# A change to a kernel

A Trainium2 kernel in raw Bass. Each change is traced through the code before it is run; then its result is given, and at the end why.

## The inputs

From the reference program:

~~~python
D_MODEL = 1024
BATCH = 1
SEQ = 128
DEPTH = 2
DEC_BATCH = 1
DEC_SEQ = 256
PAST_LEN = 128
GRID_W = 64
HEAD_DIM = 64
A_HEADS = 6
A_WIDTH = A_HEADS * HEAD_DIM
LORA_W = 64
LORA_A = 64
LORA_G = 128
N_DIR = 2
DECAY_SCALE = 0.606531
B_Q_HEADS = 6
B_KV_HEADS = 2
B_WIDTH = B_Q_HEADS * HEAD_DIM
KV_WIDTH = B_KV_HEADS * HEAD_DIM
ROPE_THETA = 10000.0
Q_BLOCK = 128
POOL_WINDOWS = (2, 4, 8, 16)
C_GROUPS = 4
C_GROUP_W = 64
C_WIDTH = C_GROUPS * C_GROUP_W
MIX_WIDTH = A_WIDTH + B_WIDTH + C_WIDTH
IN_SPLITS = (A_WIDTH, A_WIDTH, A_WIDTH, N_DIR * LORA_W, N_DIR * LORA_A, LORA_G,
             B_WIDTH, KV_WIDTH, KV_WIDTH, C_WIDTH)
IN_COLS = sum(IN_SPLITS)
N_GROUPS = 4
EXP_PER_GROUP = 4
N_EXPERTS = N_GROUPS * EXP_PER_GROUP
TOP_K_INNER = 2
D_EXPERT = 256
ALPHA = (2 * DEPTH) ** 0.25
BETA = (8 * DEPTH) ** -0.25
LN_EPS = 1e-5
GN_EPS = 64e-5
QK_EPS = 1e-6
kernel_name = "hybrid_rwkv7_gqa_pool_hmoe_diffusion_step"
F32 = jnp.float32
~~~

The reference program's inputs, by name, type and shape:

~~~text
x_prompt: float32 [1, 128, 1024]
x_sample: float32 [1, 256, 1024]
state_rwkv: float32 [1, 2, 2, 6, 64, 64]
cache_k: float32 [1, 2, 128, 2, 64]
cache_v: float32 [1, 2, 128, 2, 64]
c: float32 [1, 1024]
c_ctx: float32 [1024]
w_in: float32 [2, 1024, 2432]
w_out: float32 [2, 1024, 1024]
w_mod: float32 [2, 1024, 6144]
b_mod: float32 [2, 6144]
ln1_g: float32 [2, 1024]
ln1_b: float32 [2, 1024]
ln2_g: float32 [2, 1024]
ln2_b: float32 [2, 1024]
rw_w0: float32 [2, 2, 384]
rw_w2: float32 [2, 2, 64, 384]
rw_a0: float32 [2, 2, 384]
rw_a2: float32 [2, 2, 64, 384]
rw_g2: float32 [2, 128, 384]
rw_kk: float32 [2, 384]
rw_ka: float32 [2, 384]
rw_rk: float32 [2, 6, 64]
rw_gn_g: float32 [2, 384]
rw_gn_b: float32 [2, 384]
q_norm: float32 [2, 64]
k_norm: float32 [2, 64]
pool_w: float32 [2, 4, 64, 64]
pool_scale: float32 [2, 256]
rt_grp_w: float32 [2, 1024, 4]
rt_grp_b: float32 [2, 4]
rt_exp_w: float32 [2, 1024, 16]
rt_exp_b: float32 [2, 16]
moe_w1: float32 [2, 16, 1024, 256]
moe_w3: float32 [2, 16, 1024, 256]
moe_w2: float32 [2, 16, 256, 1024]
~~~

## The kernel

This version passes the check below. Parts that the changes do not touch are left out, as marked.

~~~python
from contextlib import ExitStack
import numpy as np
import concourse.bass as bass
from concourse import mybir
ALU = mybir.AluOpType
ACT = mybir.ActivationFunctionType
AX = mybir.AxisListType
F32 = mybir.dt.float32
U8 = mybir.dt.uint8
P = 128
DEPTH = 2
D = 1024
KT = D // P
SEQ, DEC = 128, 256
T = SEQ + DEC
NT = T // P
GRID_W = 64
HD = 64
AH = 6
NJ = AH // 2
# ... lines 21 to 26 left out
ALPHA = (2 * DEPTH) ** 0.25
# ... lines 28 to 34 left out
SLOT = 4096
IN_COLS = ((1536, 512), (2048, 384), (768, 384), (1152, 384), (0, 384), (384, 384))
OUT_TILES = (3, 3, 2)
N_MOD = 12
# ... lines 39 to 47 stand in the diff
PLACE = {item: n for n, item in enumerate(ORDER)}
N_PAR_DMAS = 19
CTILE = 32
FRONT = 19 + 12 + 4 + NJ + NJ
# ... lines 52 to 55 left out
def landed_value(n):
    return sum(16 * item_dmas(ORDER[m]) for m in range(n % RING, n + 1, RING))
def constants():
    f = np.float32
    ident = np.eye(P, dtype=f)
    ones_d = np.full((P, P), 1.0 / D, f)
    head_ones = np.kron(np.eye(2), np.ones((HD, HD))).astype(f)
# ... lines 63 to 77 left out
    def band(length):
        out = np.zeros((4, length, length), f)
        tt = np.arange(length)
        for g, w in enumerate(POOL_WINDOWS):
            lo, hi = np.clip(tt - w // 2, 0, length), np.clip(tt + w // 2, 0, length)
# ... lines 83 to 88 left out
    s, tt = np.arange(P)[:, None], np.arange(P)[None, :]
# ... lines 90 to 103 left out
def build(nc, a, out):
    y_prompt, y_sample, new_state, new_k, new_v = out
    with ExitStack() as ctx:
        def sb(name, shape, dt=F32):
            return ctx.enter_context(nc.sbuf_tensor(name, shape, dt))
        def sem(name):
            return ctx.enter_context(nc.semaphore(name))
        bank = [ctx.enter_context(nc.psum_tensor(f"bank{i}", [P, 512], F32)) for i in range(8)]
        n_mats = a["mats"].shape[1]
        cst = sb("cst", [P, n_mats])
# ... lines 114 to 117 left out
        ident, ones_d, head_ones, rot = const(P), const(P), const(P), const(P)
        rope_cos, rope_sin = const(DEC), const(DEC)
# ... lines 120 to 123 left out
        lev = sb("lev", [P, LEVELS, 3, P], U8)
        ones_row = sb("ones_row", [1, P])
        eps = sb("eps", [P, 3])
        h = sb("h", [P, KT, T])
        u = sb("u", [P, KT, T])
        mixed = u
        ring = sb("ring", [P, RING, SLOT])
        par = sb("par", [P, DEPTH, NPAR])
# ... lines 132 to 137 stand in the diff
        lora_a2 = sb("lora_a2", [P, NJ * P])
        lora_g2 = sb("lora_g2", [P, NJ * P])
        pool_w = sb("pool_w", [P, 2, HD])
        route_w = sb("route_w", [P, KT, 20])
        route_b = sb("route_b", [1, 20])
# ... lines 143 to 149 stand in the diff
            n = int(np.prod(shape))
            v = region[:, off[0]:off[0] + n]
            off[0] += n
            assert off[0] <= REGION, off[0]
            if len(shape) == 2:
                v = v.rearrange("p (a b) -> p a b", a=shape[0])
            if len(shape) == 3:
                v = v.rearrange("p (a b c) -> p a b c", a=shape[0], b=shape[1])
            return v
        r_t = view(NJ, T)
# ... lines 160 to 164 left out
        lo_g = view(T)
        v_tok = view(NT, NJ * P)
# ... lines 167 to 174 left out
        scaled = view(4, NJ, 2 * P)
        tok_m = view(2, NJ, 2 * P)
        lmasks = view(3, 4, P)
# ... lines 178 to 184 stand in the diff
        off[0] = shared
        k_t = view(NJ, T)
        lo_w = view(T)
        lo_a = view(T)
        qk = view(4, T)
# ... lines 190 to 192 left out
        vp = view(NT, T)
        ckt = view(P)
        kh_out = view(P)
        stat = view(3, 18)
        pool_d = view(2, T)
        bands = view(4 * SEQ + 8 * DEC)
# ... lines 199 to 201 left out
        prob = qk_s[:, 0:2, :]
# ... lines 203 to 240 left out
        khead_mm, rot_mm, ckt_mm = sem("khead_mm"), sem("rot_mm"), sem("ckt_mm")
# ... lines 242 to 247 left out
        modt_mm = sem("modt_mm")
# ... lines 249 to 252 left out
        head_cp, cond_up, front_cp = sem("head_cp"), sem("cond_up"), sem("front_cp")
        kh_cp, ckt_cp, prob_up, pt_cp, o_cp = sem("kh_cp"), sem("ckt_cp"), sem("prob_up"), sem("pt_cp"), sem("o_cp")
# ... lines 255 to 258 left out
        modr_cp, modt_cp = sem("modr_cp"), sem("modt_cp")
# ... lines 260 to 263 left out
        set_up, mod_up, u_up = sem("set_up"), sem("mod_up"), sem("u_up")
        qk_sq, kk_sq, qk_up, qkr_up, max_up, pn_up = (sem("qk_sq"), sem("kk_sq"), sem("qk_up"), sem("qkr_up"),
                                                      sem("max_up"), sem("pn_up"))
        rot_up = sem("rot_up")
# ... lines 268 to 276 left out
        def tc(t):
            return slice(t * P, (t + 1) * P)
        def both(m):
# ... lines 280 to 285 stand in the diff
            return bank[b][:, :].rearrange("p (q n) -> p q n", q=4)
        XL = 2 * NJ * (LEVELS - 2) + NJ
        def xi(l, s, k, j, which):
            base = (l * 3 + s) * XL
            if k < LEVELS - 1:
                return base + (k - 1) * 2 * NJ + 2 * j + which + 1
            return base + (LEVELS - 2) * 2 * NJ + j + 1
        def used(n):
            kind, l, i = ORDER[n]
            if kind == "mod":
                return mod_mm, N_MOD * l + i + 1
# ... lines 297 to 303 left out
        def skip(eng, jn, per_job):
            for s, per in per_job:
                eng.wait_ge(s, per * jn)
                eng.sem_inc(s, per)
        block = ctx.enter_context(nc.Block())
        @block.sync
        def _(sp):
            def item(n, first_expert=None):
# ... lines 312 to 317 left out
                def halves(dst, src):
                    k = dst.shape[1] // 2
                    sp.dma_start(dst[:, 0:k], src[:, 0:k]).then_inc(landed, 16)
                    sp.dma_start(dst[:, k:2 * k], src[:, k:2 * k]).then_inc(landed, 16)
# ... lines 322 to 324 left out
                elif kind == "in" and i == 0:
                    lo, n_cols = IN_COLS[0]
                    dst = w.rearrange("p (c n) -> p c n", c=KT)
                    src = a["w_in"][l].rearrange("(c p) n -> p c n", p=P)[:, :, lo:lo + n_cols]
                    for hq in range(GRP * KVH):
                        to = P * (hq % GRP) + HD * (hq // GRP)
                        sp.dma_start(dst[:, :, to:to + HD], src[:, :, hq * HD:(hq + 1) * HD]).then_inc(landed, 16)
                    sp.dma_start(dst[:, :, T:n_cols], src[:, :, T:n_cols]).then_inc(landed, 16)
                elif kind == "in":
                    lo, n_cols = IN_COLS[i]
                    halves(w[:, 0:KT * n_cols].rearrange("p (c n) -> p c n", c=KT),
                           a["w_in"][l].rearrange("(c p) n -> p c n", p=P)[:, :, lo:lo + n_cols])
                elif kind == "out":
                    lo = P * sum(OUT_TILES[:i])
                    n_cols = P * OUT_TILES[i]
                    dst = w[:, 0:KT * n_cols].rearrange("p (c n) -> p c n", c=KT)
                    src = a["w_out"][l][:, lo:lo + n_cols]
                    sp.dma_start(dst[:, 0:NJ], src[0:NJ * P].rearrange("(c p) n -> p c n", p=P)).then_inc(landed, 16)
                    for g in range(KVH):
                        lo_r = NJ * P + g * GRP * HD
                        sp.dma_start(dst[g * HD:(g + 1) * HD, NJ:2 * NJ],
                                     src[lo_r:lo_r + GRP * HD].rearrange("(c p) n -> p c n", p=HD)).then_inc(landed, 16)
                    sp.dma_start(dst[:, 2 * NJ:KT],
                                 src[2 * NJ * P:D].rearrange("(c p) n -> p c n", p=P)).then_inc(landed, 16)
# ... lines 349 to 366 left out
            while n < len(ORDER):
# ... lines 368 to 380 left out
                with sp.Else():
                    for m in range(JOB_ITEMS):
                        slot = slot_in[(n + m) % RING]
                        sp.wait_ge(slot, landed_value(n + m - RING))
                        sp.sem_inc(slot, landed_value(n + m) - landed_value(n + m - RING))
                n += JOB_ITEMS
        @block.gpsimd
        def _(pool):
            pool.dma_start(level, a["level"]).then_inc(level_in, 16)
            for l in range(DEPTH):
# ... lines 391 to 407 left out
                for d in range(2):
                    for e in range(2):
                        src = a["state_rwkv"][0, l, d].rearrange("(j e) v k -> e v j k", e=2)[e]
                        pool.dma_start(state_nat[e * HD:(e + 1) * HD, :, d, e * HD:(e + 1) * HD], src).then_inc(small_in, 16)
                pool.wait_ge(u_up, 2 * KT * l + KT)
                pool.dma_start(bands, a["bands"]).then_inc(bands_in, 16)
                pool.wait_ge(front_cp, FRONT * l + 5)
                pool.dma_start(new_v[0, l].rearrange("t h c -> t (h c)"), vp[:, 0, 0:P]).then_inc(v_out, 16)
                pool.wait_ge(kh_cp, l + 1)
                pool.dma_start(new_k[0, l].rearrange("t h c -> t (h c)"), kh_out).then_inc(k_out, 16)
                for s in range(3):
# ... lines 419 to 426 left out
                    for m in (x_m, xt_m):
                        for j in range(NJ):
                            if s > 0 and m is xt_m:
                                pool.wait_ge(sa_mm, NJ * (n - 1) + j + 1)
                            pool.tensor_copy(m[:, j], ident.unsqueeze(1).broadcast_to([P, 4, P])).then_inc(x_init, 1)
                pool.wait_ge(so_cp, 2 * (l + 1))
                for d in range(2):
                    for e in range(2):
                        dst = new_state[0, l, d].rearrange("(j e) v k -> e v j k", e=2)[e]
                        pool.dma_start(dst, state_out[e * HD:(e + 1) * HD, :, d, e * HD:(e + 1) * HD]).then_inc(s_out, 16)
# ... lines 437 to 445 left out
        def _(pe):
# ... lines 447 to 450 left out
            def attention(l):
                def unit(i):
                    return i // AH, i % AH
                def scores(i):
# ... lines 455 to 469 stand in the diff
                    n = 18 * l + i
                    pe.wait_ge(pn_up, n + 1)
                    if i >= 2:
                        pe.wait_ge(pt_cp, n - 1)
                    for c in range(1 if t == 0 else 3):
                        last = pe.transpose(bank[2 + i % 2][:, tc(c)], prob[:, i % 2, tc(c)], ident)
                    last.then_inc(pt_mm, 1)
                def outs(i):
# ... lines 478 to 481 left out
                    dst = bank[4 + t][g * HD:(g + 1) * HD, tc(j)]
                    if t == 0:
                        values = [vp[:, 0, g * HD:(g + 1) * HD]]
                    else:
                        values = [vp[:, 1, g * HD:(g + 1) * HD], vp[:, 2, g * HD:(g + 1) * HD],
                                  ctx_v[:, g * HD:(g + 1) * HD]]
                    for c, vals in enumerate(values):
# ... lines 489 to 498 stand in the diff
                        outs(i - 2)
            def pooling(l):
                pe.wait_ge(o_cp, 3 * l + 3)
                pe.wait_ge(bands_in, 16 * (l + 1))
                for c in range(2):
                    for g in range(2):
                        dst = bank[6 + c][g * HD:(g + 1) * HD, :]
                        src = slice(P + (2 * c + g) * HD, P + (2 * c + g + 1) * HD)
                        pe.matmul(dst[:, 0:P], vp[:, 0, src], band_p[:, 2 * c + g, :], start=True, stop=True)
                        for k in range(2):
                            last = pe.matmul(dst[:, P:T], vp[:, 1 + k, src], band_s[:, 2 * (2 * c + g) + k, :],
                                             start=(k == 0), stop=(k == 1))
                    last.then_inc(pool_mm, 1)
                for c in range(2):
                    pe.wait_ge(pool_cp, 2 * l + c + 1)
                    for g in range(2):
                        rows_g = slice(g * HD, (g + 1) * HD)
# ... lines 516 to 518 left out
            def rwkv_step(l, s):
# ... lines 520 to 581 left out
                if l + 1 < DEPTH:
                    pe.wait_ge(modt_cp, N_MOD * (l + 1) + 4 * (s + 1))
# ... lines 584 to 621 left out
                def outputs(j):
# ... lines 623 to 627 left out
                    for d in range(2):
# ... lines 629 to 631 left out
                        for e in range(2):
# ... lines 633 to 635 left out
                            pe.matmul(bank[b][rows_e, tc(d)], v_tok[:, t, j * P + e * HD:j * P + (e + 1) * HD],
                                      masks_of[j][:, 2, 2 * d + e, :], start=False, stop=True, skip_group_check=True)
                        dst = bank[b][:, tc(2 + d)]
                        pe.matmul(dst, tok_m[:, 1, j, tc(d)], v_tok[:, t, tc(j)], start=True, stop=False,
# ... lines 640 to 653 left out
                if s == 0:
                    pe.wait_ge(state_up, NJ * n + NJ)
                    for d2 in range(2):
                        for q in range(3):
# ... lines 658 to 679 stand in the diff
                    pe.wait_ge(ready, per(c))
                    last = pe.matmul(bank[4 + which][:, 0:T], ones_d, src[:, c, :], start=(c == 0), stop=(c == KT - 1))
                last.then_inc(ln_mm, 1)
            pe.wait_ge(cst_in, 16)
            pe.wait_ge(par_in, 16 * N_PAR_DMAS)
            for l in range(DEPTH):
                pe.transpose(bank[l][:, 0:n_par(l)], rows[0:n_par(l), l, :],
                             ident[0:n_par(l), 0:n_par(l)]).then_inc(head_mm, 1)
            pe.wait_ge(x_in_s, 16 * NT)
            for t in range(NT):
                for half in range(2):
                    for q in range(4):
                        last = pe.transpose(bank[2 + 2 * t + half][:, tc(q)], x_in[:, t, tc(4 * half + q)], ident)
                    last.then_inc(head_mm, 1)
            for l in range(DEPTH):
# ... lines 695 to 702 stand in the diff
                n_front = [0]
# ... lines 704 to 709 stand in the diff
                    return bank[b]
                for c in range(KT):
                    pe.wait_ge(u_up, 2 * KT * l + c + 1)
                for i in range(len(IN_COLS)):
# ... lines 714 to 719 stand in the diff
                                last_c = pe.matmul(dst[:, 0:n_cols], u[:, c, tc(m)], w[:, c, :],
                                                   start=(c == 0), stop=(c == KT - 1))
                            else:
# ... lines 723 to 728 stand in the diff
                            dst = front_bank()
                            pe.matmul(dst[:, 0:T], head_ones, qk_s[:, m, :], start=True, stop=True).then_inc(front_mm, 1)
                        pe.wait_ge(small_in, 16 * SMALL * (l + 1))
                        pe.transpose(bank[7][:, 0:P], ctx_k[:, :], ident).then_inc(ckt_mm, 1)
                    if i == 3:
                        pe.wait_ge(qk_up, l + 1)
                        pe.wait_ge(ckt_cp, l + 1)
                        pe.transpose(bank[7][:, 0:P], qk[:, 3, 0:P], ident).then_inc(khead_mm, 1)
                    if i >= 4:
                        if i == 4:
                            pe.wait_ge(kh_cp, l + 1)
                        else:
                            pe.wait_ge(rot_up, 2 * l + 1)
                        for m in range(2):
                            last_c = pe.matmul(bank[7][:, m * DEC:(m + 1) * DEC], rot, qk[:, 2 * (i - 4) + m, P:T],
# ... lines 744 to 750 stand in the diff
                            pe.matmul(dst[:, 0:T], w2[d * HD:(d + 1) * HD, tc(j)], lo[d * HD:(d + 1) * HD, :],
                                      start=True, stop=True).then_inc(front_mm, 1)
                pe.wait_ge(kk_sq, l + 1)
# ... lines 754 to 756 left out
                for j in range(NJ):
                    dst = front_bank()
                    for t in range(NT):
                        last = pe.transpose(dst[:, tc(t)], v_tok[:, t, tc(j)], ident)
                    last.then_inc(front_mm, 1)
                pe.wait_ge(front_cp, FRONT * (l + 1))
# ... lines 763 to 773 left out
                for j in range(NJ):
                    pe.matmul(bank[3 + j][:, 0:T], lora_g2[:, tc(j)], lo_g, start=True, stop=True).then_inc(g_mm, 1)
# ... lines 776 to 910 left out
        def _(act):
            def copy(dst, src):
                return act.activation(dst, src, ACT.Copy)
            def row(at_row, n, src, cols=P, to=0, layers=DEPTH):
                act.dma_start(rows[at_row:at_row + n, 0:layers, to:to + cols],
                              src.rearrange("l (a b) -> a l b", b=cols)).then_inc(par_in, 16)
            act.dma_start(cst[:, :], a["mats"]).then_inc(cst_in, 16)
            for s, name in enumerate(("c_ctx", "c")):
                src = a[name].rearrange("(k p) -> k p", p=P) if s == 0 else a[name][0].rearrange("(k p) -> k p", p=P)
                act.dma_start(rows[COND + KT * s:COND + KT * (s + 1), 0, :], src).then_inc(par_in, 16)
# ... lines 921 to 931 left out
            for at_row, name in ((QN, "q_norm"), (KN, "k_norm")):
                for e in range(2):
                    row(at_row, 1, a[name], HD, e * HD)
            for t in range(NT):
                src = a["x_prompt"][0] if t == 0 else a["x_sample"][0, (t - 1) * P:t * P]
                act.dma_start(x_in[:, t, :], src).then_inc(x_in_s, 16)
            for l in range(DEPTH):
                act.wait_ge(head_mm, l + 1)
                copy(par[:, l, 0:n_par(l)], bank[l][:, 0:n_par(l)]).then_inc(head_cp, 1)
            act.wait_ge(head_cp, 1)
            for k in range(KT):
                both_conds = par[:, 0, COND:COND + 2 * KT].rearrange("p (s k) -> p k s", s=2)[:, k, :].unsqueeze(1).broadcast_to([P, CTILE // 2, 2])
                last = act.activation(cond[:, k, :].rearrange("p (r s) -> p r s", s=2), both_conds, ACT.Silu)
            last.then_inc(cond_up, 1)
            for g in range(2 * NT):
                t, half = g // 2, g % 2
# ... lines 948 to 994 stand in the diff
                            n += 1
                for j in range(NJ):
                    act.activation(y_t[:, j, :], arrived(n), ACT.Sqrt).then_inc(front_cp, 1)
                    n += 1
                for j in range(NJ):
                    copy(v_t[:, j, :], arrived(n)).then_inc(front_cp, 1)
                    n += 1
            def attention(l):
                def width(i):
                    return P if i < AH else T
                def exps(i):
                    n = 18 * l + i
# ... lines 1007 to 1013 stand in the diff
                    n = 18 * l + i
                    act.wait_ge(pt_mm, n + 1)
                    if i >= 2:
                        act.wait_ge(o_mm, n - 1)
                    copy(prob_t[:, i % 2, 0:width(i)], bank[2 + i % 2][:, 0:width(i)]).then_inc(pt_cp, 1)
                def heads(t):
                    act.wait_ge(o_mm, 18 * l + AH * (t + 1))
                    copy(mixed[:, NJ:2 * NJ, tc(t)],
# ... lines 1022 to 1037 left out
            def rwkv_step(l, s):
# ... lines 1039 to 1056 left out
                for k in range(1, LEVELS):
# ... lines 1058 to 1062 left out
                    for j in range(NJ):
                        act.wait_ge(t_mm, (n * (LEVELS - 1) + k - 1) * NJ + j + 1)
                        copy(t_m[:, j], bank4(j)).then_inc(t_cp, 1)
# ... lines 1066 to 1068 left out
                for j in range(NJ):
                    act.wait_ge(rhs_mm, NJ * n + j + 1)
                    copy(r_s, bank[6][:, 0:2 * P]).then_inc(rhs_cp, 1)
                    act.wait_ge(sa_mm, NJ * n + j + 1)
                    copy(sa_s, bank[7][:, 0:2 * P]).then_inc(sa_cp, 1)
# ... lines 1074 to 1089 left out
            for l in range(DEPTH):
                front(l)
                attention(l)
                for c in range(2):
                    act.wait_ge(pool_mm, 2 * l + c + 1)
                    copy(pool_d[:, c, :], bank[6 + c][:, 0:T]).then_inc(pool_cp, 1)
                for c in range(2):
                    act.wait_ge(poolw_mm, 2 * l + c + 1)
                    act.activation(mixed[:, 2 * NJ + c, :], bank[6 + c][:, 0:T], ACT.Copy,
                                   scale=par[:, l, PSC + c:PSC + c + 1]).then_inc(poolw_cp, 1)
                act.wait_ge(rates_up, 2 * NJ * (l + 1))
                act.activation(edge, centre, ACT.Exp, scale=-DECAY).then_inc(edge_up, 1)
# ... lines 1102 to 1109 left out
                for j in range(NJ):
                    act.wait_ge(gn_mm, 2 * NJ * l + NJ + j + 1)
                    act.activation(gn_r[:, j, :], bank[j][:, 0:T], ACT.Sqrt, bias=eps[:, 1:2],
                                   scale=1.0 / HD).then_inc(gn_rt, 1)
                norm(l, 0)
                for g in range(2 * NT):
                    t, half = g // 2, g % 2
                    act.wait_ge(utok_mm, 2 * NT * l + g + 1)
                    copy(u_tok[:, t, 512 * half:512 * half + 512], bank[g][:, :]).then_inc(utok_cp, 1)
                act.wait_ge(d_up, 2 * l + 1)
                act.activation(g4[1], g4[0], ACT.Exp).then_inc(gexp_up, 1)
                act.wait_ge(d_up, 2 * l + 2)
                act.activation(g1[1], g1[0], ACT.Exp).then_inc(e2_up, 1)
                def prepared(job):
                    jn, b = JOBS * l + job, job % 2
                    for half in range(2):
                        act.wait_ge(xg_mm, 2 * jn + half + 1)
                        copy(xs[:, b, 4 * half:4 * half + 4, :], bank4(2 + half)).then_inc(xg_cp, 1)
                    act.wait_ge(misc_mm, jn + 1)
                    copy(sel_t[:, b, :], bank[7][:, 0:T])
                    copy(gates[:, b, :], bank[7][:, T:T + EPG]).then_inc(misc_cp, 1)
# ... lines 1131 to 1136 left out
                def turned(job, j):
                    act.wait_ge(ht_mm, EPG * (JOBS * l + job) + j + 1)
                    copy(hid[:, job % 2, 2 * j:2 * j + 2, :], bank4(4)[:, 0:2, :]).then_inc(ht_cp, 1)
                def down(job):
                    jn = JOBS * l + job
                    act.wait_ge(down_mm, 2 * jn + 2)
                    for half in range(2):
                        copy(ys[:, 512 * half:512 * half + 512], bank[5 + half][:, :]).then_inc(ys_cp, 1)
# ... lines 1145 to 1167 left out
            for g in range(2 * NT):
                t, half = g // 2, g % 2
                act.wait_ge(tail_mm, g + 1)
                copy(y_out[:, t, 512 * half:512 * half + 512], bank[g][:, :]).then_inc(tail_cp, 1)
        @block.vector
        def _(dve):
            steps = [0]
            def mark(ins):
                steps[0] += 1
                ins.then_inc(vec_step, 1)
                return steps[0]
            def after(n=None):
                dve.wait_ge(vec_step, steps[0] if n is None else n)
            def link(ins):
                mark(ins)
                after()
            tt, ts, stt = dve.tensor_tensor, dve.tensor_scalar, dve.scalar_tensor_tensor
            dve.memset(eps[:, 0:1], QK_EPS)
            dve.memset(eps[:, 1:2], GN_EPS)
            dve.memset(eps[:, 2:3], LN_EPS / ALPHA ** 2)
            dve.memset(ones_row[:, :], 1.0)
# ... lines 1189 to 1194 stand in the diff
                    for g, (lo, hi) in enumerate(STREAMS):
                        last = ts(u[:, c, lo:hi], h[:, c, lo:hi], mod[:, base + 8 + c, g:g + 1],
                                  mod[:, base + c, g:g + 1], ALU.mult, ALU.add)
                    last.then_inc(u_up, 1)
            def residual(l, c, base, psum, done):
                for g, (lo, hi) in enumerate(STREAMS):
                    last = stt(h[:, c, lo:hi], psum[:, lo:hi], mod[:, base + c, g:g + 1], h[:, c, lo:hi],
                               ALU.mult, ALU.add)
                last.then_inc(done, 1)
            def norm(l, which):
                n = 2 * l + which
                g0, b0 = ((LN1G, LN1B), (LN2G, LN2B))[which]
# ... lines 1207 to 1213 left out
                for c in range(KT):
                    mark(stt(h[:, c, :], h[:, c, :], par[:, l, g0 + c:g0 + c + 1], rstd, ALU.mult, ALU.mult))
                for c in range(KT):
                    after(first_step + c + 1)
                    ts(h[:, c, :], h[:, c, :], par[:, l, b0 + c:b0 + c + 1], None, ALU.add).then_inc(h_up, 1)
                dve.wait_ge(h_up, KT * (n + 1))
            def front(l):
                base = FRONT * l
                dve.wait_ge(front_cp, base + 4)
                tt(qk_s, qk, qk, ALU.mult).then_inc(qk_sq, 1)
                dve.memset(run[:, :, 0:1], 0.0)
                dve.wait_ge(front_cp, base + 14)
# ... lines 1226 to 1232 left out
                for m in range(2):
                    dve.wait_ge(rot_mm, 2 * l + m + 1)
                    tt(qk_s[:, 2 * m:2 * m + 2, P:T], bank[7][:, :].rearrange("p (m n) -> p m n", m=2),
                       rope_sin.unsqueeze(1).broadcast_to([P, 2, DEC]), ALU.mult).then_inc(rot_up, 1)
                dve.wait_ge(rot_up, 2 * (l + 1))
                tt(qk[:, :, P:T], rs[:, :, P:T], qk_s[:, :, P:T], ALU.add).then_inc(qkr_up, 1)
                dve.wait_ge(front_cp, base + 23)
# ... lines 1240 to 1243 left out
            def decays(l, d, j):
                dve.wait_ge(front_cp, FRONT * l + 35)
                lo = 9 * d + 3 * j
                for t in range(NT):
                    src = rate[:, d, j, tc(t)]
                    last = dve.tensor_tensor_scan(run[:, lo + t, 1:P + 1], src, src, 0.0, ALU.add, ALU.max)
                mark(last)
                mark(ts(kd_t[:, d, j, :], b_t[:, d, j, :], par[:, l, KAP + j:KAP + j + 1],
                        one_less_ka[:, j:j + 1], ALU.mult, ALU.add))
                after(steps[0] - 1)
                link(ts(centre[:, lo:lo + NT], run[:, lo:lo + NT, P], 0.5, None, ALU.mult))
                tt(run[:, lo:lo + NT, :], run[:, lo:lo + NT, :],
                   centre[:, lo:lo + NT].unsqueeze(2).broadcast_to([P, NT, P + 1]), ALU.subtract).then_inc(rates_up, 1)
                mark(tt(kd_t[:, d, j, :], kd_t[:, d, j, :], k_t[:, j, :], ALU.mult))
            def removal(l, j):
                dve.wait_ge(front_cp, FRONT * l + 38)
                mark(tt(kr[:, j, :], kd_t[:, 0, j, :], kd_t[:, 1, j, :], ALU.add))
                link(ts(y_t[:, j, :], y_t[:, j, :], 1e-12, None, ALU.max))
                link(dve.reciprocal(y_t[:, j, :], y_t[:, j, :]))
                link(tt(kk_t[:, j, :], kk_t[:, j, :], y_t[:, j, :], ALU.mult))
                for d in range(2):
                    mark(tt(b_t[:, d, j, :], b_t[:, d, j, :], kk_t[:, j, :], ALU.mult))
                stt(kr[:, j, :], r_t[:, j, :], par[:, l, RKP + j:RKP + j + 1], kr[:, j, :],
                    ALU.mult, ALU.mult).then_inc(bonus_in, 1)
            def attention(l):
# ... lines 1269 to 1275 stand in the diff
                    dve.wait_ge(prob_up, 18 * l + i + 1)
                    link(dve.reciprocal(stat[:, 2, i:i + 1], stat[:, 1, i:i + 1]))
                    ts(prob[:, i % 2, 0:w], prob[:, i % 2, 0:w], stat[:, 2, i:i + 1], None, ALU.mult).then_inc(pn_up, 1)
# ... lines 1279 to 1287 left out
            def scaled_first(l, s):
                n = l * 3 + s
                dve.wait_ge(exp_up, 6 * n + 4)
                for d in range(2):
                    t = tiles(s)[d]
                    mark(tt(scaled[:, 3, :, tc(d)], scaled[:, 2, :, tc(d)], kd_t[:, d, :, tc(t)], ALU.mult))
# ... lines 1294 to 1365 left out
            def heads_norm(l):
                for j in range(NJ):
                    dve.wait_ge(gn_mm, 2 * NJ * l + j + 1)
                    stt(y_t[:, j, :], bank[j][:, 0:T], -1.0 / HD, y_t[:, j, :], ALU.mult, ALU.add).then_inc(gn_c, 1)
# ... lines 1370 to 1380 left out
            def route(l):
                gd, ge, gm, ls, oh1, oh2, gtmp = g4[:7]
                (p1e, e2, mx, s_g, m1, m2, mw, den, p1, p2, rank, rank1, more, at_over, code, is_over, base_t) = g1
                nb, upto, base, here, ids, plan_f = row4
# ... lines 1385 to 1463 left out
            def experts(l):
# ... lines 1465 to 1473 left out
                def add(job):
# ... lines 1475 to 1480 left out
                for job in range(NG):
                    for j in range(EPG):
                        hidden(job, j)
                        if j == 0 and job > 0:
                            add(job - 1)
                    if job + 2 < NG:
                        choose(l, job + 2)
                add(NG - 1)
                dve.wait_ge(plan_up, l + 1)
                count = dve.value_load(plan[0:1, 0:1], min_val=0, max_val=2)
                for over in range(2):
                    job = OVER + over
                    with dve.If(count > over):
                        choose(l, job)
                        for j in range(EPG):
                            hidden(job, j)
                        add(job)
# ... lines 1498 to 1517 stand in the diff
                    tt(v_t[:, j, :], v_t[:, j, :], bank[j][:, 0:T], ALU.mult).then_inc(bonus_up, 1)
                dve.wait_ge(poolw_cp, 2 * (l + 1))
                dve.wait_ge(v_out, 16 * (l + 1))
# ... lines 1521 to 1536 left out
OUTPUTS = ((1, SEQ, D), (1, DEC, D), (1, DEPTH, 2, AH, HD, HD), (1, DEPTH, SEQ, KVH, HD), (1, DEPTH, SEQ, KVH, HD))
# ... lines 1538 to 1549 left out
~~~

## The check

Each version is built for the chip and then run in the instruction-level simulator with its race detector on. The run must end, and the outputs must be finite and agree with the reference within bounds. A version can fail by a data race, a semaphore race, a deadlock, NaN or inf, wrong values, a read of memory that it has not written, or a refusal by the build. The simulator fills memory that was never written with NaN and refuses most reads of bytes that still belong to an earlier tile.

## Change 1, to the kernel above

~~~diff
--- before.py
+++ after.py
@@ -39,9 +39,12 @@
 JOBS = NG + 2
 OVER = NG
 JOB_ITEMS = EPG + 2
-ORDER = [("mod", 0, i) for i in range(N_MOD)]
+MOD_FIRST = 4
+ORDER = [("mod", 0, i) for i in range(MOD_FIRST)]
 for _l in range(DEPTH):
-    ORDER += [("in", _l, i) for i in range(len(IN_COLS))]
+    for _i in range(len(IN_COLS)):
+        ORDER += [("in", _l, _i)] + ([("mod", 0, MOD_FIRST + _i)] if _l == 0 else [])
+    ORDER += [("mod", 0, i) for i in range(MOD_FIRST + len(IN_COLS), N_MOD)] if _l == 0 else []
     ORDER += [("mod", _l + 1, i) for i in range(N_MOD)] if _l + 1 < DEPTH else []
     ORDER += [("out", _l, i) for i in range(len(OUT_TILES))]
     ORDER += [("job", _l, i) for i in range(JOBS * JOB_ITEMS)]
@@ -132,6 +135,7 @@
         cond = sb("cond", [P, KT, CTILE])
         mod = sb("mod", [P, 48, 2])
         mod_raw = sb("mod_raw", [P, 48, 2])
+        mod_row = sb("mod_row", [P, P])
         plan = sb("plan", [1, 4], mybir.dt.int32)
         one_less_ka = sb("one_less_ka", [P, NJ])
         lora_w2 = sb("lora_w2", [P, NJ * P])
@@ -143,7 +147,7 @@
         ctx_k = sb("ctx_k", [P, P])
         ctx_v = sb("ctx_v", [P, P])
         state_nat = sb("state_nat", [P, NJ, 2, P])
-        REGION = 28300
+        REGION = 28184
         region = sb("region", [P, REGION])
         off = [0]
         def view(*shape):
@@ -178,7 +182,6 @@
         masks_of = (lmasks, at_m, t_m)
         r_s = view(2 * P)
         sa_s = view(2 * P)
-        mod_row = view(P)
         s_t = view(NJ, 2, P)
         s_hat = view(NJ, 2, P)
         s_new = view(2, P)
@@ -280,6 +283,8 @@
             return m.unsqueeze(2).broadcast_to([P, 2, 2, P])
         def n_par(l):
             return NPAR if l == 0 else COND
+        def score_bank(i):
+            return bank[(0, 1, 7)[i % 3]]
         def quad(ap):
             return ap.rearrange("p (d e) n -> p d e n", d=2)
         def bank4(b):
@@ -455,15 +460,16 @@
                     t, hq = unit(i)
                     j, g = hq % GRP, hq // GRP
                     n = 18 * l + i
-                    if i >= 2:
-                        pe.wait_ge(prob_up, n - 1)
-                        pe.wait_ge(max_up, n - 1)
+                    if i >= 3:
+                        pe.wait_ge(prob_up, n - 2)
+                        pe.wait_ge(max_up, n - 2)
+                    dst = score_bank(i)
                     q = qk[g * HD:(g + 1) * HD, j, tc(t)]
                     if t == 0:
-                        last = pe.matmul(bank[i % 2][:, 0:P], q, qk[g * HD:(g + 1) * HD, 3, 0:P], start=True, stop=True)
+                        last = pe.matmul(dst[:, 0:P], q, qk[g * HD:(g + 1) * HD, 3, 0:P], start=True, stop=True)
                     else:
-                        pe.matmul(bank[i % 2][:, 0:DEC], q, qk[g * HD:(g + 1) * HD, 3, P:T], start=True, stop=True)
-                        last = pe.matmul(bank[i % 2][:, DEC:T], q, ckt[g * HD:(g + 1) * HD, :], start=True, stop=True)
+                        pe.matmul(dst[:, 0:DEC], q, qk[g * HD:(g + 1) * HD, 3, P:T], start=True, stop=True)
+                        last = pe.matmul(dst[:, DEC:T], q, ckt[g * HD:(g + 1) * HD, :], start=True, stop=True)
                     last.then_inc(score_mm, 1)
                 def turn(i):
                     t, _ = unit(i)
@@ -489,10 +495,12 @@
                         last = pe.matmul(dst, vals, prob_t[:, i % 2, tc(c)], start=(c == 0), stop=(c == len(values) - 1))
                     last.then_inc(o_mm, 1)
                 pe.wait_ge(qkr_up, l + 1)
+                pe.wait_ge(modt_cp, N_MOD * (l + 1))
                 pe.wait_ge(ckt_cp, l + 1)
+                scores(0)
                 for i in range(18 + 2):
-                    if i < 18:
-                        scores(i)
+                    if i + 1 < 18:
+                        scores(i + 1)
                     if 1 <= i <= 18:
                         turn(i - 1)
                     if i >= 2:
@@ -658,22 +666,22 @@
                             jd = 3 * d2 + q
                             last = pe.transpose(bank[6 + d2][:, tc(q)], s_t[:, jd // 2, jd % 2, :], ident)
                         last.then_inc(so_mm, 1)
-            def mod_rows(l, i):
+            def mod_rows(l, i, dst=bank[6]):
                 m = N_MOD * l + i
                 w = item_in("mod", l, i).rearrange("p (c n) -> p c n", c=KT)
                 if m > 0:
                     pe.wait_ge(modr_cp, m)
                 for c in range(KT):
                     for q in range(4):
-                        last = pe.matmul(bank[6][CTILE * q:CTILE * (q + 1), 0:P], cond[:, c, :], w[:, c, tc(q)],
+                        last = pe.matmul(dst[CTILE * q:CTILE * (q + 1), 0:P], cond[:, c, :], w[:, c, tc(q)],
                                          start=(c == 0), stop=(c == KT - 1))
                 last.then_inc(mod_mm, 1)
-            def mod_turn(l, i):
+            def mod_turn(l, i, lo=0):
                 m = N_MOD * l + i
                 pe.wait_ge(modr_cp, m + 1)
                 if m > 0:
                     pe.wait_ge(modt_cp, m)
-                pe.transpose(bank[7][:, 0:P], mod_row, ident).then_inc(modt_mm, 1)
+                pe.transpose(bank[7][:, lo:lo + P], mod_row[:, :], ident).then_inc(modt_mm, 1)
             def norm_sums(l, which, ready, per):
                 src = h if which == 0 else sq
                 for c in range(KT):
@@ -695,8 +703,8 @@
                 if l == 0:
                     pe.wait_ge(cond_up, 1)
                     pe.wait_ge(head_cp, 8)
-                    for i in range(N_MOD + 1):
-                        if i < N_MOD:
+                    for i in range(MOD_FIRST + 1):
+                        if i < MOD_FIRST:
                             mod_rows(0, i)
                         if i >= 1:
                             mod_turn(0, i - 1)
@@ -704,6 +712,8 @@
                 def front_bank():
                     n = FRONT * l + n_front[0]
                     b = n_front[0] % 7
+                    if n_front[0] == 6 and l == 0:
+                        pe.wait_ge(modr_cp, MOD_FIRST)
                     if n_front[0] >= 7:
                         pe.wait_ge(front_cp, n - 6)
                     n_front[0] += 1
@@ -714,6 +724,15 @@
                     n_cols = IN_COLS[i][1]
                     w = item_in("in", l, i)[:, 0:KT * n_cols].rearrange("p (c n) -> p c n", c=KT)
                     for m in range(4 if i == 0 else 3):
+                        if l == 0 and m == 1:
+                            if i == 4:
+                                pe.wait_ge(kh_cp, 1)
+                            if i == 5:
+                                pe.wait_ge(rot_up, 1)
+                            pe.wait_ge(modt_cp, MOD_FIRST + i)
+                            mod_rows(0, MOD_FIRST + i, bank[7])
+                        if l == 0 and m == 2:
+                            mod_turn(0, MOD_FIRST + i, P)
                         dst = front_bank()
                         for c in range(KT):
                             if i in (1, 2):
@@ -723,6 +742,8 @@
                                 last_c = pe.matmul(dst[:, 0:T], w[:, c, tc(m)], u[:, c, :],
                                                    start=(c == 0), stop=(c == KT - 1))
                         last_c.then_inc(front_mm, 1)
+                    if l == 0:
+                        pe.wait_ge(modt_cp, MOD_FIRST + i + 1)
                     if i == 2:
                         pe.wait_ge(qk_sq, l + 1)
                         for m in range(4):
@@ -744,7 +765,13 @@
                                                start=True, stop=True)
                         last_c.then_inc(rot_mm, 1)
                 for d in range(2):
+                    if l == 0:
+                        pe.wait_ge(rot_up, 2)
+                        pe.wait_ge(modt_cp, MOD_FIRST + len(IN_COLS) + d)
+                        mod_rows(0, MOD_FIRST + len(IN_COLS) + d, bank[7])
                     for j in range(NJ):
+                        if l == 0 and j == 1:
+                            mod_turn(0, MOD_FIRST + len(IN_COLS) + d, P)
                         for w2, lo in ((lora_w2, lo_w), (lora_a2, lo_a)):
                             dst = front_bank()
                             pe.wait_ge(front_cp, FRONT * l + 16)
@@ -948,47 +975,53 @@
                 act.wait_ge(head_mm, DEPTH + g + 1)
                 copy(h[:, 4 * half:4 * half + 4, tc(t)], bank4(2 + g)).then_inc(head_cp, 1)
             act.wait_ge(set_up, 1)
-            def mod_rows(l, i):
+            def mod_rows(l, i, src=bank[6]):
                 act.wait_ge(mod_mm, N_MOD * l + i + 1)
                 if N_MOD * l + i > 0:
                     act.wait_ge(modt_mm, N_MOD * l + i)
-                copy(mod_row, bank[6][:, 0:P]).then_inc(modr_cp, 1)
-            def mod_turned(l, i):
+                copy(mod_row[:, :], src[:, 0:P]).then_inc(modr_cp, 1)
+            def mod_turned(l, i, lo=0):
                 act.wait_ge(modt_mm, N_MOD * l + i + 1)
+                if l > 0:
+                    act.wait_ge(mod_up, l)
                 copy(mod_raw[:, 4 * i:4 * i + 4, :],
-                     bank[7][:, 0:P].rearrange("p (m s) -> p m s", m=4)[:, :, 0:2]).then_inc(modt_cp, 1)
-            for i in range(N_MOD):
+                     bank[7][:, lo:lo + P].rearrange("p (m s) -> p m s", m=4)[:, :, 0:2]).then_inc(modt_cp, 1)
+            for i in range(MOD_FIRST):
                 mod_rows(0, i)
                 mod_turned(0, i)
             def front(l):
                 def arrived(n):
                     act.wait_ge(front_mm, FRONT * l + n + 1)
                     return bank[n % 7][:, 0:T]
-                jobs = [(qk[:, m, :], ACT.Copy) for m in range(4)]
-                jobs += [(vp[:, t, :], ACT.Copy) for t in range(NT)]
-                jobs += [(v_tok[:, t, :], ACT.Copy) for t in range(NT)]
-                lows = [(lo_w, ACT.Tanh), (lo_a, ACT.Copy), (lo_g, ACT.Sigmoid)]
-                rest = [(r_t[:, j, :], ACT.Copy) for j in range(NJ)]
-                rest += [(k_t[:, j, :], ACT.Copy) for j in range(NJ)]
                 n = 0
-                for dst, func in jobs:
-                    act.activation(dst, arrived(n), func).then_inc(front_cp, 1)
-                    n += 1
+                def rest_of_mod(k, m):
+                    if l == 0 and m == 1:
+                        mod_rows(0, MOD_FIRST + k, bank[7])
+                    if l == 0 and m == 2:
+                        mod_turned(0, MOD_FIRST + k, P)
+                def evacuate(k, jobs):
+                    nonlocal n
+                    for m, (dst, func) in enumerate(jobs):
+                        rest_of_mod(k, m)
+                        act.activation(dst, arrived(n), func).then_inc(front_cp, 1)
+                        n += 1
+                evacuate(0, [(qk[:, m, :], ACT.Copy) for m in range(4)])
+                evacuate(1, [(vp[:, t, :], ACT.Copy) for t in range(NT)])
+                evacuate(2, [(v_tok[:, t, :], ACT.Copy) for t in range(NT)])
                 for m in range(4):
                     act.activation(rs[:, m, :], arrived(n), ACT.Sqrt, bias=eps[:, 0:1], scale=1.0 / HD).then_inc(front_cp, 1)
                     n += 1
                 act.wait_ge(ckt_mm, l + 1)
                 copy(ckt, bank[7][:, 0:P]).then_inc(ckt_cp, 1)
-                for dst, func in lows:
-                    act.activation(dst, arrived(n), func).then_inc(front_cp, 1)
-                    n += 1
+                evacuate(3, [(lo_w, ACT.Tanh), (lo_a, ACT.Copy), (lo_g, ACT.Sigmoid)])
                 act.wait_ge(khead_mm, l + 1)
                 copy(kh_out, bank[7][:, 0:P]).then_inc(kh_cp, 1)
-                for dst, func in rest:
-                    act.activation(dst, arrived(n), func).then_inc(front_cp, 1)
-                    n += 1
+                evacuate(4, [(r_t[:, j, :], ACT.Copy) for j in range(NJ)])
+                evacuate(5, [(k_t[:, j, :], ACT.Copy) for j in range(NJ)])
                 for d in range(2):
+                    rest_of_mod(len(IN_COLS) + d, 1)
                     for j in range(NJ):
+                        rest_of_mod(len(IN_COLS) + d, j + 1 if j else 0)
                         for dst, col in ((rate, W0), (b_t, A0)):
                             act.activation(dst[:, d, j, :], arrived(n), ACT.Sigmoid,
                                            bias=par[:, l, col + 3 * d + j:col + 3 * d + j + 1]).then_inc(front_cp, 1)
@@ -1007,7 +1040,7 @@
                     act.wait_ge(max_up, n + 1)
                     if i >= 2:
                         act.wait_ge(pt_mm, n - 1)
-                    act.activation(prob[:, i % 2, 0:width(i)], bank[i % 2][:, 0:width(i)], ACT.Exp,
+                    act.activation(prob[:, i % 2, 0:width(i)], score_bank(i)[:, 0:width(i)], ACT.Exp,
                                    bias=stat[:, 0, i:i + 1], scale=HD ** -0.5,
                                    accum_out=stat[:, 1, i:i + 1]).then_inc(prob_up, 1)
                 def turned(i):
@@ -1189,6 +1222,17 @@
             dve.memset(state_nat[:, :, :, :], 0.0).then_inc(set_up, 1)
             dve.wait_ge(level_in, 16)
             link(dve.tensor_copy(lev[:, :, :, :].rearrange("p a b n -> p (a b n)"), level))
+            def finish_mod(l, lo, hi):
+                link(tt(mod[:, lo:hi, :], mod_raw[:, lo:hi, :],
+                        par[:, l, lo:hi].unsqueeze(2).broadcast_to([P, hi - lo, 2]), ALU.add))
+                for base in (0, 24):
+                    if lo <= base + 8 < hi:
+                        mark(ts(mod[:, base + 8:base + 16, :], mod[:, base + 8:base + 16, :], 1.0, None, ALU.add))
+                    if lo <= base + 16 < hi:
+                        mark(ts(mod[:, base + 16:base + 24, :], mod[:, base + 16:base + 24, :], 1.0 / ALPHA, None, ALU.mult))
+                after()
+                if hi == 48:
+                    dve.sem_inc(mod_up, 1)
             def modulate(l, which):
                 base = 24 * which
                 for c in range(KT):
@@ -1269,7 +1313,7 @@
                 def maxima(i):
                     w = P if i < AH else T
                     dve.wait_ge(score_mm, 18 * l + i + 1)
-                    link(dve.tensor_reduce(stat[:, 2, i:i + 1], bank[i % 2][:, 0:w], AX.X, ALU.max, negate=True))
+                    link(dve.tensor_reduce(stat[:, 2, i:i + 1], score_bank(i)[:, 0:w], AX.X, ALU.max, negate=True))
                     ts(stat[:, 0, i:i + 1], stat[:, 2, i:i + 1], HD ** -0.5, None, ALU.mult).then_inc(max_up, 1)
                 def normal(i):
                     w = P if i < AH else T
@@ -1498,20 +1542,22 @@
                     with dve.Else():
                         skip(dve, JOBS * l + job, ((sel_up, 1), (hid_up, EPG), (z2_up, KT)))
             for l in range(DEPTH):
-                dve.wait_ge(modt_cp, N_MOD * (l + 1))
-                dve.wait_ge(head_cp, 8)
-                link(tt(mod[:, :, :], mod_raw[:, :, :],
-                        par[:, l, 0:48].unsqueeze(2).broadcast_to([P, 48, 2]), ALU.add))
-                for which in range(2):
-                    lo = 24 * which
-                    mark(ts(mod[:, lo + 8:lo + 16, :], mod[:, lo + 8:lo + 16, :], 1.0, None, ALU.add))
-                    mark(ts(mod[:, lo + 16:lo + 24, :], mod[:, lo + 16:lo + 24, :], 1.0 / ALPHA, None, ALU.mult))
+                if l == 0:
+                    dve.wait_ge(modt_cp, MOD_FIRST)
+                    dve.wait_ge(head_cp, 8)
+                    finish_mod(0, 0, 16)
+                else:
+                    dve.wait_ge(modt_cp, N_MOD * (l + 1))
+                    finish_mod(l, 0, 48)
                 link(ts(one_less_ka[:, :], par[:, l, KAP:KAP + NJ], -1.0, 1.0, ALU.mult, ALU.add))
                 if l == 0:
                     dve.wait_ge(cst_in, 16)
                 modulate(l, 0)
                 front(l)
                 attention(l)
+                if l == 0:
+                    dve.wait_ge(modt_cp, N_MOD)
+                    finish_mod(0, 16, 48)
                 for j in range(NJ):
                     dve.wait_ge(bonus_mm, NJ * l + j + 1)
                     dve.wait_ge(front_cp, FRONT * (l + 1))
~~~

### Trace

1. Hunks in order.
- ORDER: four mod items first, then layer 0 "in" items each followed by one mod item (4..9), then mod 10, 11.
- mod_row leaves the region for its own tensor (128 columns); REGION 28300 to 28184.
- score_bank: banks 0, 1, 7 by i % 3, in PE scores, ACT exps and DVE maxima; scores are issued one unit ahead; waits become n - 2.
- PE mod_rows gains dst, mod_turn gains lo; the prologue runs 4 items; front_bank gains a wait at its 7th use; front interleaves items 4..11 in bank 7.
- ACT mirrors this; mod_turned waits mod_up for l > 0.
- DVE finish_mod splits the modulation 0..16 and 16..48.

2. Item order against PE consumption. ORDER after the change: mod 0..3, in 0, mod 4, in 1, mod 5, ..., in 5, mod 9, mod 10, mod 11. PE takes item_in("in", 0, i) before the m loop, then mod 4+i at m == 1, and d = 0, 1 take 10 and 11. The count is unchanged: 12 + 6 items. Slots are refilled when used(n) is met: mod_mm reaches N_MOD*l+i+1 and in items use left-out counts. Does any refill wait on a later item in the ring? The sync queue walks ORDER sequentially; item n waits for the item n - RING use. With RING at least 2, in i and mod 4+i are both resident. The in item is held through m == 2, 3 while mod is used at m == 1. RING = 1 would block, but `slot_in[(n + m) % RING]` with JOB_ITEMS = 6 and the name imply several; its line is left out. The use of "in" by a front_mm count finishes after the mod's mod_mm, which only delays the later refill. Closed as far as printed.

3. Space. mod_row is 512 bytes; the region loses 116 columns, 464 bytes. Net growth is 48 bytes per partition. The views lose 128 columns, so 28184 is 12 above the old slack-adjusted minimum at worst: old views used at most 28300, hence at most 28172 on the path containing mod_row. Could the k_t overlay path be the larger? `off[0] = shared` restarts, and that path does not lose 128 columns. Its total has left-out views (lines 190–192, 199–201). Part sum after shared: 3*384 + 384 + 384 + 1536 + 1152 + 128 + 128 + 54 + 768 + 512*... bands is 4*128 + 8*256 = 2560; the total cannot be formed, and the assert guards it. Total SBUF growth is 48 bytes, small.

4. Why mod_row had to move: in the old form mod_row shared bytes with `rate` of the front stage. In the new form it is a separate tensor, so writes during front by ACT (modr_cp) do not touch `rate`. The rows written: four blocks of CTILE = 32 make 128 partitions, full; all 128 columns are copied. No unwritten read.

5. Front, l = 0, i = 0. PE m = 0: front_bank gives bank 0. m = 1: wait modt_cp >= 4, met by the prologue. mod_rows(0, 4, bank 7): wait modr_cp >= 4. Bank 7 columns 0:128 are written; the last bank 7 access was ACT's mod_turned(3), and modt_cp 4 covers it. m = 2: mod_turn(0, 4, P): wait modr_cp >= 5 and modt_cp >= 4; transpose to bank 7[128:256]. ACT: evacuate m = 0, then rest_of_mod at m = 1: mod_mm >= 5, modt_mm >= 4, copy, modr_cp = 5. Then front job 1 waits front_mm 2. At m == 2 ACT waits modt_mm >= 5, which PE issues before m = 2's matmul. PE at m = 2 needs modr_cp 5, produced before ACT's wait for front 1. No cycle. modt_cp = 5.
Is the ACT read of bank 7[0:128] ordered with PE's transpose into the same bank? The transpose waits modr_cp 5; yes.

6. The end of i: PE waits modt_cp >= 5 + i before leaving. For i = 2, bank 7 then takes the ctx_k transpose: modt_cp 7 covers. ACT: evacuate(2) has modt at m = 2 before job 9; no dependence on later PE. For i = 3: m == 1, mod 7 into bank 7 waits modt_cp 7, but bank 7 held the ctx_k transpose, read by ACT for ckt_cp. Is ckt_cp waited before mod 7's matmul? PE at i = 3, m == 1 waits only for kh_cp at i == 4 and rot_up at i == 5. mod_rows waits `pe.wait_ge(modr_cp, m)` with m = 7, met by mod 6 earlier. ckt_cp is waited after the m loop at i == 3. So what else orders it? front_bank: before m = 1 at i = 3 PE has run front_bank for n = 4+3+3+4 = 14 (m = 0): waits front_cp >= 14 - 6 = 8. ACT's ckt copy comes after front_cp 14 jobs (4+3+3+4 = 14). So front_cp 8 does not cover it.

7. Test of a race at i = 3. PE: transposes of ctx_k into bank 7[0:128], ckt_mm; then i = 3: item_in wait (DMA), m = 0 matmuls, then `pe.wait_ge(modt_cp, MOD_FIRST + i)` = 7. modt_cp 7 is incremented by ACT in evacuate(2) at m == 2, before job 9, before the four rs Sqrt copies and before `copy(ckt, bank[7][:, 0:P])`. PE's own wait at i = 2's end already required 7. So nothing makes mod 7's matmul into bank7[:, 0:P] wait for the ckt copy. Could item_in("mod", 0, 7) order it? That waits on landed DMA, whose issue depends on ring slots freed by used(n - RING), PE events alone (mod_mm, and in items by front_mm presumably); ACT's ckt copy is not among them in the printed line `return mod_mm, ...`. Does small_in or qk_sq help? Both precede ckt_mm. Does norm_k scale matter? ACT's front_cp 14 waits front_mm of rs matmuls, not a PE wait.

8. Same bytes: both accesses are bank 7, columns 0:128, all partitions. ACT read against PE write, unordered in the printed lines. The Trainium skill's PSUM page states that a TensorE write and a ScalarE read on one bank × quadrant must be separated by a semaphore. The engines are independent, so distance in time does not order them. If PE wins, ckt also holds modulation rows.

9. Was this guarded before? Earlier bank 7 use at i = 3 was only the khead transpose, after ckt_cp. The author added analogous waits at 4 and 5 (kh_cp, rot_up), but not at 3. Correction check: could ACT's rest_of_mod order it? ACT reaches mod_rows 7 after the ckt copy, but that is after PE's write. PE mod_turn waits modr_cp 8, after the write. No cover for the first write.

10. Remaining places. i = 4: kh_cp covers the khead read; rot_mm of m = 0 into bank 7 follows modt_cp 9. i = 5: rot_up 1 covers. d = 0: rot_up 2 covers; d = 1: modt_cp 11. Bank 6 at n_front 6 waits modr_cp 4, closing prologue reads.

11. Attention: scores(3) reuses bank 0 with prob_up and max_up n - 2 = 2, where n = 3 for layer 0: prob_up >= 1 means unit 0 done. scores(i + 1) precedes turn(i - 1); scores(2) at i = 1 needs nothing; scores(4) at i = 3 needs unit 1's prob_up, while ACT exps(3) needs pt_mm for unit 1, issued at i = 2. No cycle. scores(2) uses bank 7: the modt_cp 12 wait covers it, and qkr_up follows rot reads.

12. finish_mod(0, 0, 16): base 0 adds 1 at 8..16. finish_mod(0, 16, 48): scales 16..24, adds 1 at 32..40, scales 40..48. mod_up increments at hi == 48; layer 1 rewrites mod_raw after mod_up 1. DVE does that after attention, before anything waiting on layer 1's turns. These close.

13. Forecast: the unordered bank 7 pair at layer 0, i = 3 (mod 7's matmul against ACT's ckt copy) is met in the front of layer 0, before any output, and the race detector should report it. Left-out used() lines cannot name an ACT event likely to close it.

Verdict before the run: it fails with a data race (chance of passing: 9 in 100).

### Result

The version failed with a data race.

~~~text
PsumBankConflict: PSUM bank conflict (core 0): PE WRITE(bank7) and the earlier Activation READ(bank7) both use PSUM bank 7, partitions 0-31, and nothing orders them: the earlier instruction is Activation instruction #68 and engine PE is only synchronized with Activation instructions through #62.
Prior Instruction I-7405 : ACT Activation wait:S[ckt_mm]>=1 out=[dt.float32@region_set+21942:[[28184, 128], [1, 128]]] in=[dt.float32@bank7_set:[[512, 128], [1, 128]], 0, 1, 0] func=ActivationFunctionType.Copy  update:S[ckt_cp]++1
Current Instruction I-1196 :  PE Matmult wait:S[modr_cp]>=7 out=[dt.float32@bank7_set:[[512, 32], [1, 128]]] in=[dt.float32@ring_set+8192:[[12288, 128], [1, 128]], dt.float32@cond_set:[[256, 128], [1, 32]]] start_tensor_calc=True stop_tensor_calc=False tile_size=(128, 32) tile_position=(0, 0) 
~~~

## Trying a fix

Step 7 found this fault. The message's Activation instruction #68, which waits for `ckt_mm` at 1, is the ckt copy; the PE Matmult waiting for `modr_cp` at 7 is mod 7's first matmul. PE is synchronized only through #62, so i == 3 needs a `ckt_cp` wait.

~~~diff
--- before.py
+++ after.py
@@ -728,4 +728,6 @@
                             if i == 4:
                                 pe.wait_ge(kh_cp, 1)
+                            if i == 3:
+                                pe.wait_ge(ckt_cp, 1)
                             if i == 5:
                                 pe.wait_ge(rot_up, 1)
~~~

The new wait puts mod 7's matmul after the ckt copy. It cannot close a cycle: ACT reaches that copy after fourteen front copies and `ckt_mm`, whose matmuls and transpose PE has already issued. The other printed takeovers of bank 7 have waits on `kh_cp`, `rot_up` or `modt_cp`. The remaining risk is a hidden second fault, in the shifted region views or the left-out lines that use them. Chance of passing: 80 in 100.

The patched version passed the check.

The run confirms the cause and, in the simulator only, that the patch cures the fault. It gives up a small overlap: PE no longer starts mod 7, or the `m == 1` matmuls after it, before the `ckt` copy has ended. The `m == 2` matmuls were held already: `mod_turn` before them waits for `modr_cp` at 8, which ACT posts after the `ckt` copy. The forecast's "have waits on `kh_cp`, `rot_up` or `modt_cp`" is false: later `scores` wait on `prob_up` and `max_up`, `pooling` on `o_cp`.

## Why change 1 failed

The deciding rule is from the Trainium skill's PSUM page: two engines' accesses to one bank and quadrant have to be ordered by a semaphore. Before the change the next write to bank 7 was the transpose of the K heads, behind `pe.wait_ge(ckt_cp, l + 1)`; that wait remained, but after the new matmul. On a chip, overlap raises a collision with wrong data, and an early write would put modulation rows into `ckt`; this was not run.

The trace in hindsight. The trace's forecast was right, and by the real cause. Steps 6 and 7 decided it.

Step 11 is false in "prob_up and max_up n - 2 = 2, where n = 3": 3 - 2 = 1, the value its next words use. Step 13 is unsupported in "before any output": the `new_v` store waits for `front_cp` >= 5, posted before the `ckt` copy, so it may already be issued.

Steps 2, 3, 4 and 7 leaned on left-out lines (`RING`, views, `shared`, `used`). The message's ring row of 12288 over `SLOT` 4096 gives a ring of 3, which settles step 2's doubt; the built program settles step 3's space. The patched version, which adds nothing but this wait, supports the closings in steps 10 to 12 in the simulator.

To carry over. When new matmuls are threaded into a PSUM bank that already carries other short-lived results, list at each insertion point the earlier accesses to the same bank and quadrants by other engines. Check that a wait, on that access's own semaphore or through a chain that follows its completion, stands before the new write rather than after it.
